# A change to a kernel

A Trainium2 kernel in Tile. Each change is traced through the code before it is run; then its result is given, and at the end why.

## The inputs

From the reference program:

~~~python
D_MODEL = 1024
BATCH = 1
SEQ = 256
DEPTH = 2
F32 = jnp.float32
GRID_W = 64
CTX_LEN = 256
EPS = 1e-6
LRU_WIDTH = D_MODEL // 2
LRU_BLOCKS = 8
LRU_BLOCK = LRU_WIDTH // LRU_BLOCKS
LRU_C = 8.0
CONV_W = 4
CONV_PAD = (2, 1)
GLA_HEADS = 4
GLA_DK = 64
GLA_DV = 128
GLA_KEY = GLA_HEADS * GLA_DK
GLA_VAL = GLA_HEADS * GLA_DV
GLA_RANK = 16
GLA_TAU = 16.0
GLA_CHUNK = 64
MIX_WIDTH = LRU_WIDTH + GLA_VAL
EVEN_SPLITS = (LRU_WIDTH, LRU_WIDTH, GLA_KEY, GLA_KEY, GLA_VAL, GLA_VAL, GLA_RANK, GLA_RANK)
EVEN_IN = sum(EVEN_SPLITS)
ATT_HEADS = 8
KV_HEADS = 2
Q_PER_KV = ATT_HEADS // KV_HEADS
HEAD_DIM = 128
ROPE_THETA = 10000.0
Q_BLOCK = 128
QKV_SPLITS = (ATT_HEADS * HEAD_DIM, KV_HEADS * HEAD_DIM, KV_HEADS * HEAD_DIM)
QKV_WIDTH = sum(QKV_SPLITS)
N_GROUPS = 4
EXPERTS_PER_GROUP = 4
N_EXPERTS = N_GROUPS * EXPERTS_PER_GROUP
EXPERT_HIDDEN = 512
TOP_K = 2
kernel_name = "hybrid_rglru_gla_gqa_hmoe_dit"
~~~

The reference program's inputs, by name, type and shape:

~~~text
x: float32 [1, 256, 1024]
c: float32 [1, 1024]
ctx: float32 [1, 256, 1024]
c_ctx: float32 [1024]
norm1: float32 [2, 1024]
norm2: float32 [2, 1024]
w_ada: float32 [2, 1024, 6144]
b_ada: float32 [2, 6144]
ev_w_in: float32 [1, 1024, 2592]
ev_conv_w: float32 [1, 4, 512]
ev_conv_b: float32 [1, 512]
ev_lru_wa: float32 [1, 2, 8, 64, 64]
ev_lru_ba: float32 [1, 2, 512]
ev_lru_wi: float32 [1, 2, 8, 64, 64]
ev_lru_bi: float32 [1, 2, 512]
ev_lru_lam: float32 [1, 2, 512]
ev_gla_wg: float32 [1, 2, 16, 256]
ev_gla_bg: float32 [1, 2, 256]
ev_gla_norm: float32 [1, 128]
ev_w_out: float32 [1, 1024, 1024]
od_w_qkv: float32 [1, 1024, 1536]
od_q_norm: float32 [1, 128]
od_k_norm: float32 [1, 128]
od_w_o: float32 [1, 1024, 1024]
moe_wg: float32 [2, 1024, 4]
moe_bg: float32 [2, 4]
moe_we: float32 [2, 1024, 16]
moe_be: float32 [2, 16]
moe_w1: float32 [2, 16, 1024, 512]
moe_w3: float32 [2, 16, 1024, 512]
moe_w2: float32 [2, 16, 512, 1024]
~~~

## The kernel

This version passes the check below. Parts that the changes do not touch are left out, as marked.

~~~python
from contextlib import ExitStack
import numpy as np
import concourse.bass as bass
import concourse.tile as tile
from concourse import mybir
from concourse._compat import with_exitstack
from concourse.masks import make_identity
F32 = mybir.dt.float32
F32R = mybir.dt.float32r
BF16 = mybir.dt.bfloat16
I32 = mybir.dt.int32
AF = mybir.ActivationFunctionType
ALU = mybir.AluOpType
AX = mybir.AxisListType
PSUM = bass.MemoryType.PSUM
DRAM = bass.MemoryType.DRAM
P = 128
D = 1024
KD = D // P
NTOK = 512
EPS = 1e-6
NE = 16
FAR = 16384.0
HEADS = 4
CH = 64
GELU_C = 0.7978845608028654
ADA_PER = 2
ADA_GAP = 8
N_TMP0 = 6
N_WIDE = 8
# ... lines 31 to 33 left out
X4 = 1
YB = 1
B1_ = 1
ATT_LAG = 2
N_ACC = 4
N_RAW = 4
N_SPLIT = 4
@with_exitstack
def backbone(ctx, tc, I, out, dbg=None):
    nc = tc.nc
    act, dve, pool, pe, sp = nc.scalar, nc.vector, nc.gpsimd, nc.tensor, nc.sync
    const = ctx.enter_context(tc.tile_pool(name="const", bufs=1))
    rt = ctx.enter_context(tc.tile_pool(name="rt", bufs=1))
    raw_p = ctx.enter_context(tc.tile_pool(name="raw", bufs=N_RAW))
    split_p = ctx.enter_context(tc.tile_pool(name="split", bufs=N_SPLIT))
    acc_p = ctx.enter_context(tc.tile_pool(name="acc", bufs=N_ACC, space=PSUM))
    aux_p = ctx.enter_context(tc.tile_pool(name="aux", bufs=3, space=PSUM))
    ada_p = ctx.enter_context(tc.tile_pool(name="ada", bufs=1, space=PSUM))
    dram = ctx.enter_context(tc.tile_pool(name="dram", bufs=1, space=DRAM))
    def D_(name, ap):
        if dbg is not None:
            dbg(name, ap)
    def acc():
        return acc_p.tile([P, 512], F32, tag="acc", name="acc")
    def aux():
        return aux_p.tile([P, 512], F32, tag="aux", name="aux")
    order, where = [], {}
    slots = [(raw_p, "raw")] * N_RAW
    def plan(key, src):
        where[key] = len(order)
        order.append((key, src))
    def plan_unit(name, w, b):
        for h in range(2):
            plan((name, b, h), w[b, :, h * 2048:(h + 1) * 2048])
    def ada_src(l, j, k):
        return I["w_ada"][l].rearrange("(p k) n -> p k n", k=KD)[:, k, j * 2048:(j + 1) * 2048]
    loaded = {}
    state = {"next": 0, "turn": 0, "high": True}
    class Pair:
        def __init__(self, *tiles):
            self.tiles = tiles
        def __getitem__(self, key):
            a, b = key[1].start, key[1].stop
            return self.tiles[a // 1024][:, a % 1024:(b - 1) % 1024 + 1]
    def pump(end):
        while state["next"] < min(len(order), end):
# ... lines 80 to 87 left out
            elif pl is split_p:
                r = Pair(*(pl.tile([P, 1024], F32R, tag=t, name="raw").bitcast(F32) for t in ("hi", "lo")))
                for n in range(2):
                    sp.dma_start(r.tiles[n], src[:, n * 1024:(n + 1) * 1024])
            else:
                r = pl.tile([P, 2048], F32, tag=tag, name="raw")
# ... lines 94 to 97 left out
    def feed(key):
        state["fed"] = where[key]
        pump(state["fed"] + len(slots))
        return loaded.pop(key)
    def more_slots(pl, n):
        slots[state["turn"]:state["turn"]] = [(pl, "raw")] * n
        pump(state["fed"] + 1 + len(slots))
# ... lines 105 to 116 left out
    def plan_ada(n):
        for a in ada_left[:n]:
            plan(("ada", *a), ada_src(*a))
        del ada_left[:n]
    plan_ada(ADA_GAP)
    def w13(n, l, e, h):
        w = I[("w1", "w3")[n]][l, e].rearrange("(p k) n -> p (k n)", k=KD)
        plan((n, l, e, h), w[:, h * 2048:(h + 1) * 2048])
    def w2_(l, e, h):
        w = I["w2"][l, e].rearrange("(p k) n -> p (k n)", k=4)
        plan((2, l, e, h), w[:, h * 2048:(h + 1) * 2048])
# ... lines 128 to 150 left out
    ident = const.tile([P, P], F32, name="ident")
    make_identity(nc, ident)
    cv = const.tile([P, KD, 2], F32, name="cv")
    sp.dma_start(cv, I["cvec"])
    n1c = const.tile([P, 2, KD], F32, name="n1c")
    sp.dma_start(n1c, I["n1c"])
    mod = [const.tile([P, 512], F32, name=f"mod{l}") for l in range(2)]
    for l in range(2):
        sp.dma_start(mod[l], I["bada"][l])
    cT = const.tile([P, KD, 42], F32, name="cT")
    pool.memset(cT, 0.0)
    ce = const.tile([P, KD, 2], F32, name="ce")
# ... lines 163 to 166 left out
    half_neg = const.tile([P, 16], F32, name="half_neg")
    pool.memset(half_neg, -0.5)
    def rsqrt(dst, ssum, n, scale):
        v = const.tile([P, n], F32, tag="rs_v", name="rs_v", bufs=3)
        dve.tensor_scalar(v, ssum, scale, EPS, op0=ALU.mult, op1=ALU.add)
        rsqrt_of(dst, v, n)
    def rsqrt_of(dst, v, n):
        t = const.tile([P, n], F32, tag="rs_t", name="rs_t", bufs=3)
        pool.tensor_tensor(dst, v, half_neg[:, 0:n], op=ALU.pow)
        dve.tensor_tensor(t, dst, dst, op=ALU.mult)
        dve.scalar_tensor_tensor(t, t, -0.5, v, op0=ALU.mult, op1=ALU.mult)
        dve.scalar_tensor_tensor(dst, t, 1.5, dst, op0=ALU.add, op1=ALU.mult)
    ada_ps = {}
    def ada_step(l, j, k):
        if k == 0:
            ada_ps["ps"] = ada_p.tile([P, 512], F32, tag="ada", name="ada")
        ps, b = ada_ps["ps"], 3 * l + j
        r = feed(("ada", l, j, k))
        for c in range(4):
            pe.matmul(ps[32 * c:32 * c + 32, :], cT[:, k, 10 - 2 * b:42 - 2 * b], r[:, c * 512:(c + 1) * 512],
                      start=(k == 0), stop=(k == KD - 1))
        if k == KD - 1:
            dve.tensor_tensor(mod[l], ps, mod[l], op=ALU.add)
    ada_todo = [(l, j, k) for l in range(2) for j in range(3) for k in range(KD)]
    def ada_go(n):
        for _ in range(min(n, len(ada_todo))):
            ada_step(*ada_todo.pop(0))
    def ada_cols(l):
# ... lines 195 to 199 left out
        A1 = const.tile([P, KD, 2], F32, name=f"A1{l}")
        B1 = const.tile([P, KD, 2], F32, name=f"B1{l}")
# ... lines 202 to 207 left out
    def rows(alloc, i, b, m, c, row_alloc=None):
        t = alloc("modc")
        pool.dma_start(t.rearrange("(c r) n -> c r n", r=32)[c:c + 2, 0, :],
                       m.rearrange("(c r) n -> c r n", r=32)[c:c + 2, 2 * b + i, :])
        out_ = []
        for h in range(2):
            r = (row_alloc or alloc)("row")
            pool.partition_broadcast(r, t[32 * (c + h):32 * (c + h) + 1, :])
            out_.append(r)
        return out_
    def rows_pe(alloc, i, b, m, c):
        out_ = []
        for h in range(2):
            ps, r = aux(), alloc("row")
            n = 32 * (c + h) + 2 * b + i
            pe.matmul(ps, ident[:, n:n + 1].to_broadcast([P, P]), m, start=True, stop=True)
            act.activation(r, ps, AF.Copy)
            out_.append(r)
        return out_
    def carve(wide):
        left = []
        def take(name):
            if not left:
                w = wide(name)
                left.extend(w[:, m, :] for m in range(4))
            return left.pop(0)
        return take
    def scale2(alloc, l):
        n2 = alloc("n2")
        sp.dma_start(n2, I["n2rows"][l])
        dve.scalar_tensor_tensor(n2, mod[l], 1.0, n2, op0=ALU.add, op1=ALU.mult)
        return n2
    def split(src, on_act=True):
        hi = split_p.tile([P, 1024], F32R, tag="hi", name="whi")
        lo = split_p.tile([P, 1024], F32R, tag="lo", name="wlo")
        with ExitStack() as high:
            if state["high"]:
                high.enter_context(tc.high_priority())
            if on_act:
                act.activation(hi, src, AF.Copy)
            else:
                dve.tensor_copy(hi, src)
            dve.tensor_tensor(lo, src, hi.bitcast(F32), op=ALU.subtract)
        return hi, lo
    def mm3(ps, a, b, first, last):
        pe.matmul(ps, a[0], b[0], start=first, stop=False)
        pe.matmul(ps, a[0], b[1], start=False, stop=False)
        pe.matmul(ps, a[1], b[0], start=False, stop=last)
    pending = []
    def flush():
        todo = list(pending)
        pending.clear()
        for f in todo:
            f()
    def unit_cols(name, b, hT, done, tokens_still, tiles=range(4), halves=(0, 1), after=None, on_act=True,
                  by_tile=False):
# ... lines 264 to 298 left out
    xres = const.tile([P, 4, D], F32, name="xres")
    def norm_T(hp, wide):
        ss = const.tile([P, 4], F32, name="ss1")
        rs = const.tile([P, 4], F32, name="rs1")
        hhi = hp.tile([P, KD, NTOK], F32R, tag="hhi", name="hhi")
        hlo = hp.tile([P, KD, NTOK], F32R, tag="hlo", name="hlo")
        for t in range(4):
            jk = split_p.tile([P, D], F32R, tag="hi", name="jk")
            act.activation(jk, xres[:, t, :], AF.Square, accum_out=ss[:, t:t + 1])
            rsqrt(rs[:, t:t + 1], ss[:, t:t + 1], 1, 1.0 / D)
        for t in range(4):
            dve.tensor_scalar(xres[:, t, :], xres[:, t, :], rs[:, t:t + 1], None, op0=ALU.mult)
        xts = []
        for k in range(KD):
            ps = aux()
            for t in range(4):
                pe.transpose(ps[:, t * P:(t + 1) * P], xres[:, t, k * P:(k + 1) * P], ident)
            if k % 4 == 0:
                xw = wide("xw")
# ... lines 318 to 329 left out
    rwt = rt.tile([P, 2, KD, 20], F32, name="rwt")
    rbt = rt.tile([P, 2, 20], F32, name="rbt")
    pri = rt.tile([P, 4], F32, name="pri")
    tri = rt.tile([P, 2, P], BF16, name="tri")
    iota = rt.tile([P, P], F32, name="iota")
    tid = rt.tile([P, 4], F32, name="tid")
    def load_router():
        sp.dma_start(rwt, I["rw"])
        sp.dma_start(rbt, I["rb"])
        sp.dma_start(pri, I["pri"])
        sp.dma_start(iota, I["iota"])
        sp.dma_start(tid, I["tid"])
        pool.memset(tri, 1.0)
        pool.affine_select(tri[:, 0, :], tri[:, 0, :], pattern=[[1, P]], compare_op=ALU.is_gt, fill=0.0,
                           base=0, channel_multiplier=-1)
    h2d = {l: dram.tile([(4, 2)[l] * P, D], F32, name=f"h2d{l}") for l in range(2)}
    yd = {l: dram.tile([2 * (4, 2)[l] * P, D], F32, name=f"yd{l}") for l in range(2)}
    def fetch_moe(l, d4, t, NT):
        ys = d4("ya"), d4("yb")
        for k, y in enumerate(ys):
            sp.dma_start(y, yd[l][(k * NT + t) * P:(k * NT + t + 1) * P, :])
        return ys
    def add_moe(l, ys, t, NT, g2):
        ya, yb = ys
        pool.tensor_tensor(ya, ya, yb, op=ALU.add)
        for n in range(2):
            sl = slice(n * 512, (n + 1) * 512)
            x = xres[:, 4 - NT + t, sl]
            dve.tensor_tensor(ya[:, sl], ya[:, sl], g2[n], op=ALU.mult)
            dve.tensor_tensor(x, x, ya[:, sl], op=ALU.add)
    class Route:
        pass
    ssq = rt.tile([P, 4, 2], F32, name="ssq")
    def square(t, n, jk):
        act.activation(jk, xres[:, t, n * 512:(n + 1) * 512], AF.Square, accum_out=ssq[:, t, n:n + 1])
        if n == 0:
            dve.tensor_scalar(ssq[:, t, 0:1], ssq[:, t, 0:1], 1.0 / D, EPS, op0=ALU.mult, op1=ALU.add)
        else:
            dve.scalar_tensor_tensor(ssq[:, t, 1:2], ssq[:, t, 1:2], 1.0 / D, ssq[:, t, 0:1],
                                     op0=ALU.mult, op1=ALU.add)
    def mod2(l, wide, tmp, streams):
        n2 = scale2(tmp, l)
        A2, B2 = {}, {}
        cut = carve(wide) if wide else tmp
        for i in streams:
            A2[i] = rows(tmp, i, 3 * l + 2, n2, 0, cut)
        for i in streams:
            B2[i] = rows(tmp, i, 3 * l + 1, mod[l], 2, cut)
        return A2, B2
    def route(l, NT, tmp, stream, h2_of, AB):
        R = Route()
        t0 = 4 - NT
        A2, B2 = AB
        pl = ada_p.tile([P, 512], F32, tag="ada", name="pl") if l else acc()
        R.h2 = {}
        def tile_(t):
            i = stream(t)
            x = xres[:, t0 + t, :]
            rs = rt.tile([P, 1], F32, tag=f"r2{t}", name="r2")
            rsqrt_of(rs, ssq[:, t0 + t, 1:2], 1)
            h2 = R.h2[t] = h2_of(t)
            hv = h2.rearrange("q (k p) -> q p k", k=KD)
            for n in range(2):
                a = tmp("xa2")
# ... lines 394 to 396 left out
            if l == 0:
                sp.dma_start(h2d[l][t * P:(t + 1) * P, :], h2)
        def logits(t):
            h2 = R.h2[t]
            for hf in range(2):
                ps = aux()
                for kk in range(4):
                    k = 4 * hf + kk
                    pe.transpose(ps[:, kk * P:(kk + 1) * P], h2[:, k * P:(k + 1) * P], ident)
                hT = tmp("h2T")
                act.activation(hT, ps, AF.Copy)
                for kk in range(4):
                    pe.matmul(pl[:, t * 20:(t + 1) * 20], hT[:, kk * P:(kk + 1) * P], rwt[:, l, 4 * hf + kk, :],
                              start=(hf + kk == 0), stop=(4 * hf + kk == 7))
        R.tile, R.logits = tile_, logits
        R.finish = lambda: route_end(R, l, NT, pl)
        return R
    def route_end(R, l, NT, pl):
        NTK = NT * P
        def st(name, *shape):
            return rt.tile([P, NT, *shape], F32, tag=name, name=name)
# ... lines 418 to 421 left out
        def bc(a, n=4):
            return a.to_broadcast([P, NT, n])
        def first_max(x, nm):
            m, eq, km, oh = st(nm + "m", 1), st(nm + "e", 4), st(nm + "k", 1), st(nm + "o", 4)
            dve.tensor_reduce(m, x, axis=AX.X, op=ALU.max)
            dve.tensor_tensor(eq, x, bc(m), op=ALU.is_equal)
            dve.tensor_tensor(eq, eq, pri3, op=ALU.mult)
            dve.tensor_reduce(km, eq, axis=AX.X, op=ALU.max)
            dve.tensor_tensor(oh, pri3, bc(km), op=ALU.is_equal)
            return m, oh
        gm, go = first_max(lg[:, :, 0:4], "g")
        ex, gs, es, tm = st("ex", 4), st("gs", 1), st("es", 4), st("tm", 4, 4)
# ... lines 434 to 443 left out
        M = [st(f"M{k}", 4, 4) for k in range(2)]
# ... lines 445 to 448 left out
        M = [m.rearrange("p t g e -> p t (g e)") for m in M]
        Mb = rt.tile([P, NT, NE], BF16, tag="Mb", name="Mb")
# ... lines 451 to 467 left out
        cnt = rt.tile([P, 1], F32, tag="cnt", name="cnt")
        R.cnt = rt.tile([P, 1], I32, tag="cnti", name="cnti")
        dve.tensor_reduce(cnt, pp[:, 64:64 + NE], axis=AX.X, op=ALU.max)
        dve.tensor_copy(R.cnt, cnt)
        def prepare():
            tp_ = st("tp_", NE)
            R.pk = [st(f"pk{k}", 1) for k in range(2)]
            R.vals = []
            for k in range(2):
                dve.tensor_tensor(tp_, M[k], pos, op=ALU.mult)
                dve.tensor_reduce(R.pk[k], tp_, axis=AX.X, op=ALU.add)
                v = rt.tile([P, NT, 3, NE], F32, tag=f"vals{k}", name=f"vals{k}")
                row = rt.tile([P, NT], F32, tag=f"dst{k}", name=f"dst{k}")
                dve.tensor_scalar(row, tid[:, 0:NT], float(k * NTK), None, op0=ALU.add)
                for n, s in enumerate((tid[:, 0:NT], row, wq[k].rearrange("p t o -> p (t o)"))):
                    dve.tensor_tensor(v[:, :, n, :], M[k], s.unsqueeze(2).to_broadcast([P, NT, NE]), op=ALU.mult)
                R.vals.append(v)
        def tables(base, nm):
            ps = aux()
            for n in range(2 * NT):
                t, k = n // 2, n % 2
                oh = rt.tile([P, P], F32, tag="oh", name="oh", bufs=2)
                dve.tensor_scalar(oh, iota, float(base), R.pk[k][:, t, :], op0=ALU.add, op1=ALU.is_equal)
                pe.matmul(ps[:, 0:48], oh, R.vals[k][:, t].rearrange("p a e -> p (a e)"),
                          start=(n == 0), stop=(n == 2 * NT - 1))
            w = rt.tile([P, NE], F32, tag=nm + "w", name=nm + "w")
            ix = rt.tile([P, 2 * NE], I32, tag=nm + "i", name=nm + "i")
            far = rt.tile([P, 2 * NE], F32, tag=nm + "f", name=nm + "f")
            dve.tensor_scalar(far, ps[:, 0:32], 0.0, FAR, op0=ALU.is_equal, op1=ALU.mult)
            dve.scalar_tensor_tensor(far, ps[:, 0:32], -1.0, far, op0=ALU.add, op1=ALU.add)
            dve.tensor_copy(ix, far)
            dve.tensor_copy(w, ps[:, 32:48])
            return ix, w
        R.M, R.pos, R.wq, R.prepare, R.tables = M, pos, wq, prepare, tables
        return R
    def gather(l, dst, idx):
        n = h2d[l].shape[0]
        pool.indirect_dma_start(out=dst, out_offset=None, in_=h2d[l],
                                in_offset=bass.IndirectOffsetOnAxis(ap=idx, axis=0),
                                bounds_check=n - 1, oob_is_err=False)
    def scatter(l, idx, src):
        n = yd[l].shape[0]
        pool.indirect_dma_start(out=yd[l], out_offset=bass.IndirectOffsetOnAxis(ap=idx, axis=0),
                                in_=src, in_offset=None, bounds_check=n - 1, oob_is_err=False)
    def spare(l, wk, d4, e, jx, jw, nb=2):
        ci = wk.tile([P, 2], I32, tag="ci", name="ci")
        cw = wk.tile([P, 1], F32, tag="cw", name="cw")
        dve.tensor_copy(ci[:, 0:1], jx[:, bass.ds(e, 1)])
        dve.tensor_copy(ci[:, 1:2], jx[:, bass.ds(e + NE, 1)])
        dve.tensor_copy(cw, jw[:, bass.ds(e, 1)])
        xg = d4("xgv")
        pool.memset(xg, 0.0)
        gather(l, xg, ci[:, 0:1])
        xT = d4("xTv")
        for hf in range(2):
            ps = aux()
            for kk in range(4):
                k = 4 * hf + kk
                pe.transpose(ps[:, kk * P:(kk + 1) * P], xg[:, k * P:(k + 1) * P], ident)
            act.activation(xT[:, hf * 512:(hf + 1) * 512], ps, AF.Copy)
        he = wk.tile([P, 4, P], F32, tag="he", name="hev", bufs=nb)
        for m in range(4):
            ps = aux()
            for n, w in enumerate((I["w1"], I["w3"])):
                wt = d4("wv")
                src = w[l, bass.ds(e, 1)].rearrange("o (p k) n -> (o p) k n", k=KD)
                sp.dma_start(wt.rearrange("p (k n) -> p k n", k=KD), src[:, :, m * P:(m + 1) * P])
                for k in range(KD):
                    pe.matmul(ps[:, n * P:(n + 1) * P], xT[:, k * P:(k + 1) * P], wt[:, k * P:(k + 1) * P],
                              start=(k == 0), stop=(k == KD - 1))
            sl = wk.tile([P, 512], F32, tag="sl", name="slv", bufs=nb)
            act.activation(sl[:, 0:P], ps[:, 0:P], AF.Silu)
            dve.tensor_tensor(he[:, m, :], sl[:, 0:P], ps[:, P:2 * P], op=ALU.mult)
        ps = aux()
        for k in range(4):
            pe.transpose(ps[:, k * P:(k + 1) * P], he[:, k, :], ident)
        hT = wk.tile([P, 512], F32, tag="sl", name="hTv", bufs=nb)
        act.activation(hT, ps, AF.Copy)
        y = d4("yv")
        for m in range(4):
            wt = d4("wv")
            src = I["w2"][l, bass.ds(e, 1)].rearrange("o (k p) n -> (o p) k n", p=P)
            sp.dma_start(wt.rearrange("p (k n) -> p k n", k=4), src[:, :, m * 256:(m + 1) * 256])
            ps = aux()
            for k in range(4):
                pe.matmul(ps[:, 0:256], hT[:, k * P:(k + 1) * P], wt[:, k * 256:(k + 1) * 256],
                          start=(k == 0), stop=(k == 3))
            act.activation(y[:, m * 256:(m + 1) * 256], ps[:, 0:256], AF.Copy, scale=cw)
        scatter(l, ci[:, 1:2], y)
    for t in range(4):
        src = I["ctx"] if t < 2 else I["x"]
        sp.dma_start(xres[:, t, :], src[(t % 2) * P:(t % 2 + 1) * P, :])
    pa = ExitStack()
    hp = pa.enter_context(tc.tile_pool(name="hp", bufs=1))
    tp = pa.enter_context(tc.tile_pool(name="tp", bufs=N_TMP0))
    wp = pa.enter_context(tc.tile_pool(name="wp", bufs=N_WIDE))
    def tmp(name="t"):
        return tp.tile([P, 512], F32, tag="t", name=name)
    def wide(name="w"):
        return wp.tile([P, 4, 512], F32, tag="w", name=name)
    hT = norm_T(hp, wide)
    pcol = const.tile([P, 4, 12], F32, name="pcol")
# ... lines 570 to 572 left out
    hb = const.tile([P, 4, 4], F32, name="hb")
    dve.tensor_scalar(hb, pcol[:, :, 5:9], 0.5, None, op0=ALU.mult)
    lam = pcol[:, :, 9:11]
    sp4, nsp4, e_, w_, w2s, s_ = (const.tile([P, 4, 2], F32, name=f"lam{n}") for n in range(6))
# ... lines 577 to 592 left out
    def take_xa(m, ps):
        act.activation(xa[:, m, :], ps, AF.Copy)
        v, o = (x[:, m, :].rearrange("p (s n) -> p s n", s=2) for x in (xa, u))
        dve.tensor_scalar(o, v, pcol[:, m, 2:3], pcol[:, m, 4:5], op0=ALU.mult, op1=ALU.add)
        for j in (0, 1, 3):
            a, b = max(0, 2 - j), 256 - max(0, j - 2)
            dve.scalar_tensor_tensor(o[:, :, a:b], v[:, :, a + j - 2:b + j - 2], pcol[:, m, j:j + 1], o[:, :, a:b],
                                     op0=ALU.mult, op1=ALU.add)
    hsum = {}
    def lru(d):
        th, a, b, q = (wide(n) for n in ("th", "a", "b", "q"))
        for m in range(4):
# ... lines 605 to 612 left out
            dve.scalar_tensor_tensor(b[:, m, :], b[:, m, :], 1.0, u[:, m, :], op0=ALU.add, op1=ALU.mult)
            pool.tensor_tensor(q[:, m, :], a[:, m, :], a[:, m, :], op=ALU.mult)
            dve.scalar_tensor_tensor(q[:, m, :], q[:, m, :], 1.0, th[:, m, :], op0=ALU.add, op1=ALU.mult)
        act.activation(q, q, AF.Sqrt, scale=0.25)
        for m in range(4):
            h, am, bm = th[:, m, :], a[:, m, :], b[:, m, :]
            (pool if m % 2 else dve).tensor_tensor(bm, bm, q[:, m, :], op=ALU.mult)
            if d == 0:
                dve.tensor_tensor_scan(h, am, bm, 0.0, op0=ALU.mult, op1=ALU.add)
            else:
                for s, init in ((0, 0.0), (256, h[:, 0:1])):
                    sl = slice(s, s + 256)
                    dve.tensor_tensor_scan(h[:, sl][:, ::-1], am[:, sl][:, ::-1], bm[:, sl][:, ::-1],
                                           init, op0=ALU.mult, op1=ALU.add)
                pool.tensor_tensor(hsum[0][:, m, :], hsum[0][:, m, :], h, op=ALU.add)
        if d == 0:
            hsum[0] = th
    unit_cols("w_in", 0, hT, take_xa, False)
    gbc = const.tile([P, 2, 2], F32, name="gbc")
    sp.dma_start(gbc, I["gbc"])
    gnb = const.tile([P, P], F32, name="gnb")
    sp.dma_start(gnb, I["gnb"])
    msk = const.tile([P, 2, P], I32, name="msk")
    sp.dma_start(msk, I["gmask"])
    wlr = hp.tile([P, KD, 32], F32, name="wlr")
# ... lines 638 to 641 left out
    zero = tmp("zero")
    pool.memset(zero, 0.0)
    for n in range(2):
        act.dma_start(yd[0][n * NTOK:(n + 1) * NTOK, :].rearrange("(p r) (c n) -> p (r c) n", p=P, n=512),
                     zero.unsqueeze(1).to_broadcast([P, 8, 512]))
    qk = wide("qk")
    def take_qk(m, ps):
        with tc.high_priority():
            act.activation(qk[:, m, :], ps, AF.Copy)
    unit_cols("w_in", 1, hT, take_qk, False, after=lambda: ada_go(ADA_PER))
    lru(1)
    plr = aux()
# ... lines 654 to 672 left out
    for d in range(2):
        smk.append(tmp("smk"))
        pool.memset(smk[d], 1.0)
        pool.memset(smk[d].rearrange("p (c i) -> p c i", i=CH)[:, :, (0, CH - 1)[d]:(1, CH)[d]], 0.0)
    for n in range(4):
        r = slice(None) if n < 2 else slice(None, None, -1)
# ... lines 679 to 682 left out
    dec = const.tile([P, 4, 8], F32, name="dec")
    for d in range(2):
# ... lines 685 to 692 left out
        act.activation(kg[:, dd, :], g[:, dd, :], AF.Exp, scale=-1.0 / 16)
        pool.tensor_tensor(kg[:, dd, :], kg[:, dd, :], qk[:, 2:4, :], op=ALU.mult)
        act.activation(qg[:, dd, :], g[:, dd, :], AF.Exp, scale=1.0 / 16)
        dve.scalar_tensor_tensor(qg[:, dd, :], qg[:, dd, :], 0.125, qk[:, 0:2, :], op0=ALU.mult, op1=ALU.mult)
    vt = wide("v")
    def take_v(m, ps):
        with tc.high_priority():
            act.activation(vt[:, m, :], ps, AF.Copy)
    unit_cols("w_in", 2, hT, take_v, True, after=lambda: ada_go(ADA_PER))
    kdT = wide("kdT")
    for n in range(4):
# ... lines 704 to 707 left out
    S = {}
    for d in range(2):
        seq = list(range(8)) if d == 0 else [3, 2, 1, 0, 7, 6, 5, 4]
        for ct in range(2):
            n4 = 2 * d + ct
            dsb = [aux(), aux()]
            for c in seq[:-1]:
                pr, t = c % 2, c // 2
                row = slice(pr * CH, (pr + 1) * CH)
                for hp_ in range(2):
                    h = 2 * ct + hp_
                    pe.matmul(dsb[pr][hp_ * CH:(hp_ + 1) * CH, t * P:(t + 1) * P],
                              kdT[row, n4, t * P + hp_ * CH:t * P + (hp_ + 1) * CH],
                              vt[row, t, h * P:(h + 1) * P], start=True, stop=True)
            st = xres[:, n4, :].rearrange("p (c e) -> p c e", c=8)
            for n, c in enumerate(seq[:-1]):
                nx = seq[n + 1]
# ... lines 725 to 732 left out
    def take_r(m, ps):
        th = sg[:, m, :]
        act.activation(th, ps, AF.Tanh, scale=0.5)
        dve.scalar_tensor_tensor(th, th, 1.0, ps, op0=ALU.add, op1=ALU.mult)
        th3 = th.rearrange("p (h e) -> p h e", h=4)
        dve.scalar_tensor_tensor(th3, th3, 0.5, gnb.unsqueeze(1).to_broadcast([P, 4, P]),
                                 op0=ALU.mult, op1=ALU.mult)
    unit_cols("w_in", 3, hT, take_r, True, after=lambda: ada_go(ADA_PER))
    oss = const.tile([P, 16], F32, name="oss")
    ors = const.tile([P, 16], F32, name="ors")
    ob = wide("ob")
    half = [slice(pr * CH, (pr + 1) * CH) for pr in range(2)]
    for tpr in range(2):
        at = {}
        for d in range(2):
            ps = [aux(), aux()]
            for ti in range(2):
                tok = slice((2 * tpr + ti) * P, (2 * tpr + ti + 1) * P)
                for ct in range(2):
                    for pr, row in enumerate(half):
                        pe.matmul(ps[pr][:, (2 * ti + ct) * P:(2 * ti + ct + 1) * P],
                                  kg[row, 2 * d + ct, tok], qg[row, 2 * d + ct, tok], start=True, stop=True)
            for pr in range(2):
                a = at[d, pr] = tmp("at")
                pool.memset(a, 0.0)
                dve.copy_predicated(a.rearrange("p (n i) -> p n i", n=4),
                                    msk[:, d:d + 1, :].to_broadcast([P, 4, P]),
                                    ps[pr].rearrange("p (n i) -> p n i", n=4))
        ps = [aux(), aux()]
        for ti in range(2):
            t = 2 * tpr + ti
            for ct in range(2):
# ... lines 765 to 770 left out
                for cp in range(2):
                    c = 2 * t + cp
                    dirs = [d for d in range(2) if c != (0, 3)[d]]
                    for d in dirs:
                        for pr, row in enumerate(half):
                            pe.matmul(ps[pr][half[cp], reg], qg[row, 2 * d + ct, c * CH:(c + 1) * CH],
                                      S[d, ct][row, c, :], start=False, stop=(d == dirs[-1]))
        for pr in range(2):
            o, jk = ob[:, 2 * tpr + pr, :], tmp("jk")
# ... lines 780 to 786 left out
    mhi = hp.tile([P, KD, NTOK], F32R, tag="hhi", name="mhi")
    mlo = hp.tile([P, KD, NTOK], F32R, tag="hlo", name="mlo")
# ... lines 789 to 798 left out
    def take_ga(m, ps):
        x2, x3 = tmp("ga2"), tmp("ga3")
        act.activation(x2, ps, AF.Square)
        dve.tensor_scalar(x2, x2, 0.044715, 1.0, op0=ALU.mult, op1=ALU.add)
        dve.tensor_tensor(x3, x2, ps, op=ALU.mult)
        act.activation(x3, x3, AF.Tanh, scale=GELU_C)
        dve.scalar_tensor_tensor(x3, x3, 1.0, ps, op0=ALU.add, op1=ALU.mult)
        dve.scalar_tensor_tensor(ya[:, m, :], x3, 0.5, ya[:, m, :], op0=ALU.mult, op1=ALU.mult)
    unit_cols("w_in", 4, hT, take_ga, False, after=lambda: ada_go(ADA_PER))
    for b in range(4):
        ps = aux()
# ... lines 810 to 817 left out
    for t in range(4):
        src = I["ctx"] if t < 2 else I["x"]
        pool.dma_start(xres[:, t, :], src[(t % 2) * P:(t % 2 + 1) * P, :])
    cut = carve(wide)
    g1 = [rows(tmp, i, 1, mod[0], 0, cut) for i in range(2)]
    AB = mod2(0, wide, tmp, (0, 1))
    h2x = {}
    def h2_of(t):
        if t % 2 == 0:
            h2x[t // 2] = wide("h2x").rearrange("p m n -> p (m n)").rearrange("p (t d) -> p t d", t=2)
        return h2x[t // 2][:, t % 2, :]
    for n in range(2):
        if n == 1:
            R = route(0, 4, tmp, lambda t: int(t < 2), h2_of, AB)
        def add_res(t, ps, n=n):
            y = tmp("y")
            sl = slice(n * 512, (n + 1) * 512)
            dve.tensor_tensor(y, ps, g1[int(t < 2)][n], op=ALU.mult)
            dve.tensor_tensor(xres[:, t, sl], xres[:, t, sl], y, op=ALU.add)
            square(t, n, y)
            if n == 1:
                R.tile(t)
                pending.append(lambda: R.logits(t))
        unit_cols("w_out", n, (mhi, mlo), add_res, True, halves=(1, 0), by_tile=(n == 1))
    ada_go(ADA_GAP)
    flush()
    for t in range(4):
        D_(f"x1{t}", xres[:, t, :])
    R.finish()
    pa.close()
    raw2_p = ctx.enter_context(tc.tile_pool(name="raw2", bufs=N_RAW2, side="right", reuse_waits="tile"))
    more_slots(raw2_p, N_RAW2)
    pm = ExitStack()
    wk = pm.enter_context(tc.tile_pool(name="wk", bufs=2, reuse_waits="tile"))
    def d4(name):
        return wk.tile([P, D], F32, tag="d4", name=name, bufs=9)
    R.prepare()
    ix, wgt = R.tables(0, "t0")
    def rowt(name):
        return wk.tile([P, 512], F32, tag="g2", name=name, bufs=4)
    xs, hs = {}, {}
    y_junk = [wk.tile([P, 512], F32, name=f"jk{n}", bufs=1) for n in range(2)]
    def prep_x(e):
        xg = d4("xg")
        if e < 5:
            pool.memset(xg, 0.0)
        gather(0, xg, ix[:, e:e + 1])
        xh = wk.tile([P, KD, P], F32R, tag="xh", name="xh")
        xl = wk.tile([P, KD, P], F32R, tag="xl", name="xl")
# ... lines 867 to 875 left out
    def hidden(e, n, h):
        if h == 0:
            hs[e, n] = acc()
        raw = feed((n, 0, e, h))
        xh, xl = xs[e]
        for q in range(2):
            wh, wl = split(raw[:, q * 1024:(q + 1) * 1024])
            for kk in range(2):
                k = 4 * h + 2 * q + kk
                mm3(hs[e, n], (xh[:, k, :], xl[:, k, :]), [x[:, kk * 512:(kk + 1) * 512] for x in (wh, wl)],
                    k == 0, k == KD - 1)
    state["high"] = False
    back = wk.tile([P, 512], F32, name="back", bufs=1)
    def last_tokens():
        v = [rt.tile([P, 4, 1], F32, tag=f"lt{n}", name="lt") for n in range(4)]
# ... lines 891 to 899 left out
        for t in range(4):
            ow = rt.tile([P, P], F32, tag="oh", name="ow", bufs=2)
# ... lines 902 to 905 left out
    prep_x(1)
    rv = nc.values_load(R.cnt[0:1, 0:1], min_val=0, max_val=NTOK)
    with tc.If(rv > P):
        for base in range(P, NTOK, P):
            jx, jw = R.tables(base, "tv")
            with tc.For_i(0, NE, 1) as e:
                spare(0, wk, d4, e, jx, jw)
    hidden(0, 0, 0)
    for e in range(NE):
        hidden(e, 0, 1)
        state["high"] = True
        sl = wk.tile([P, 512], F32, tag="sl", name="sl")
        act.activation(sl, hs[e, 0], AF.Silu)
        hidden(e, 1, 0)
        if e == NE - 1:
            parts = [fetch_moe(0, d4, t, 4) for t in range(4)]
        hidden(e, 1, 1)
        he = wk.tile([P, 4, P], F32, tag="he", name="he")
        dve.tensor_tensor(he.rearrange("q k p -> q p k"), sl.rearrange("q (p k) -> q p k", k=4),
                          hs[e, 1].rearrange("q (p k) -> q p k", k=4), op=ALU.mult)
        ps = aux()
        for k in range(4):
            pe.transpose(ps[:, k * P:(k + 1) * P], he[:, k, :], ident)
        hh = wk.tile([P, 512], F32R, tag="hh", name="hh")
        hl = wk.tile([P, 512], F32R, tag="hl", name="hl")
# ... lines 931 to 934 left out
        py = [acc(), acc()]
        for h in range(2):
            raw = feed((2, 0, e, h))
            for q in range(2):
# ... lines 939 to 941 left out
                for n in range(2):
                    ws = slice(n * 512, (n + 1) * 512)
                    mm3(py[n], (hh[:, ks], hl[:, ks]), (wh[:, ws], wl[:, ws]), k == 0, k == 3)
        if e + 2 < NE:
            prep_x(e + 2)
# ... lines 947 to 949 left out
        if e == 4:
            g2 = [rows_pe(rowt, i, 2, mod[0], 2) for i in range(2)]
        if e < NE - 1:
            y = d4("y")
            for n in range(2):
                act.activation(y[:, n * 512:(n + 1) * 512], py[n], AF.Copy, scale=wgt[:, e:e + 1])
            scatter(0, ix[:, NE + e:NE + e + 1], y)
    for t in range(4):
        add_moe(0, parts[t], t, 4, g2[int(t < 2)])
    for i, tiles in ((1, (0, 1)), (0, (2, 3))):
        y = d4("yl")
        for n in range(2):
            dve.tensor_tensor(y[:, n * 512:(n + 1) * 512], py[n], g2[i][n], op=ALU.mult)
        for t in tiles:
            for n in range(2):
                sl = slice(n * 512, (n + 1) * 512)
                ps = (acc, aux)[n]()
                pe.matmul(ps, back[:, t * P:(t + 1) * P], y[:, sl], start=True, stop=True)
                dve.tensor_tensor(xres[:, t, sl], xres[:, t, sl], ps, op=ALU.add)
                square(t, n, y_junk[n])
    ada_go(KD)
    pm.close()
    for t in range(4):
        D_(f"x2{t}", xres[:, t, :])
    pb = ExitStack()
    hp1 = pb.enter_context(tc.tile_pool(name="hp1", bufs=1, reuse_waits="tile"))
    px = ExitStack()
    xp = px.enter_context(tc.tile_pool(name="xn", bufs=4, reuse_waits="tile"))
    rope = hp1.tile([P, 2, 2, 64], F32, name="rope")
    act.dma_start(rope, I["rope"])
    qkn = hp1.tile([P, 2, P], F32, name="qkn")
    act.dma_start(qkn, I["qkn"])
    raw3_p = ctx.enter_context(tc.tile_pool(name="raw3", bufs=2, side="right", reuse_waits="tile"))
    hs1 = [[pl.tile([P, KD, 256], F32R, tag=(t, "raw")[n], name="h1") for n, pl in enumerate((hp1, raw3_p))]
           for t in ("hhi", "hlo")]
    A1, B1 = A1B1
    for s, tiles in ((1, (0, 1)), (0, (2, 3))):
        xn = {}
        for t in tiles:
            rs = rt.tile([P, 1], F32, tag=f"r1{t}", name="r1")
            rsqrt_of(rs, ssq[:, t, 1:2], 1)
            xn[t] = xp.tile([P, D], F32, tag="xn", name="xn")
            dve.tensor_scalar(xn[t], xres[:, t, :], rs, None, op0=ALU.mult)
        for k2 in range(0, KD, 2):
            ps = aux()
# ... lines 995 to 998 left out
            for k in (k2, k2 + 1):
                v = xp.tile([P, 256], F32, tag="v", name="v")
# ... lines 1001 to 1006 left out
        def __init__(self, tiles):
            self.tiles = tiles
        def __getitem__(self, key):
            _, k, t = key
            return self.tiles[t.start // 256][:, k, t.start % 256:(t.stop - 1) % 256 + 1]
    hT = [Tokens(x) for x in hs1]
    px.close()
    tp1 = pb.enter_context(tc.tile_pool(name="tp1", bufs=N_TMP1, reuse_waits="tile"))
    def tmp1(name="t"):
        return tp1.tile([P, 512], F32, tag="t", name=name)
    def heads(raw, w, n, t):
        hs_ = hp1.tile([P, n], F32, tag="hs", name="hs", bufs=4)
        rs = hp1.tile([P, n], F32, tag="hr", name="hr", bufs=4)
# ... lines 1020 to 1036 left out
        dve.tensor_tensor(a4[:, :, 1, :], x1, si, op=ALU.mult)
        pool.tensor_tensor(b4[:, :, 0, :], x2, si, op=ALU.mult)
        pool.tensor_tensor(b4[:, :, 1, :], x2, co, op=ALU.mult)
        dve.tensor_tensor(z4[:, :, 0, :], a4[:, :, 0, :], b4[:, :, 0, :], op=ALU.subtract)
        dve.tensor_tensor(z4[:, :, 1, :], a4[:, :, 1, :], b4[:, :, 1, :], op=ALU.add)
        return z
    kT = hp1.tile([P, 2, 512], F32, name="kT")
    vv = hp1.tile([P, 4, 256], F32, name="vv")
    def take_kv(t, ps):
        act.activation(vv[:, t, :], ps[:, 256:512], AF.Copy)
        z = heads(ps[:, 0:256], 1, 2, t)
        def turn():
            pt = aux()
            for g in range(2):
                pe.transpose(pt[:, g * P:(g + 1) * P], z[:, g * P:(g + 1) * P], ident)
            act.activation(kT[:, :, t * P:(t + 1) * P], pt[:, 0:256].rearrange("p (g n) -> p g n", g=2), AF.Copy)
        pending.append(turn)
    unit_cols("w_qkv", 2, hT, take_kv, True, by_tile=True)
    qT = {}
    def take_q(b):
        def f(t, ps):
            z = heads(ps, 0, 4, t)
            def turn():
                pt = aux()
                for h in range(4):
                    pe.transpose(pt[:, h * P:(h + 1) * P], z[:, h * P:(h + 1) * P], ident)
                qT[b, t] = hp1.tile([P, 512], F32, name=f"qT{b}{t}")
                act.activation(qT[b, t], pt, AF.Copy)
            pending.append(turn)
        return f
    for b in range(2):
# ... lines 1068 to 1071 left out
    ohi = hp1.tile([P, KD, 256], F32R, tag="hhi", name="ohi")
    olo = hp1.tile([P, KD, 256], F32R, tag="hlo", name="olo")
    SC = float(P) ** -0.5
    prob, pT = {}, {}
    def scores(h, t):
        ps = acc()
        pe.matmul(ps, qT[h // 4, t][:, (h % 4) * P:(h % 4 + 1) * P], kT[:, h // 4, :], start=True, stop=True)
        mx = hp1.tile([P, 1], F32, tag="mx", name="mx", bufs=4)
        sm = hp1.tile([P, 1], F32, tag="sm", name="sm", bufs=4)
        dve.tensor_reduce(mx, ps, axis=AX.X, op=ALU.max)
        dve.tensor_scalar(mx, mx, -SC, None, op0=ALU.mult)
        p = prob[h, t] = tmp1("p")
        act.activation(p, ps, AF.Exp, scale=SC, bias=mx, accum_out=sm)
        dve.reciprocal(sm, sm)
        dve.tensor_scalar(p, p, sm, None, op0=ALU.mult)
    def values(h, t):
        g, p = h // 4, prob.pop((h, t))
        pt = aux()
        for k in range(4):
# ... lines 1091 to 1096 left out
        if t == 3:
            def out_():
                po = acc()
                q = pT.pop(h)
                for k in range(4):
                    pe.matmul(po[:, 0:256], vv[:, k, g * P:(g + 1) * P], q[k // 2][:, (k % 2) * 256:(k % 2 + 1) * 256],
                              start=(k == 0), stop=(k == 3))
                act.activation(ohi[:, h, :], po[:, 0:256], AF.Copy)
                dve.tensor_tensor(olo[:, h, :], po[:, 0:256], ohi[:, h, :].bitcast(F32), op=ALU.subtract)
            pending.append(out_)
    items = [(h, t) for h in range(8) for t in (2, 3)]
    for n in range(ATT_LAG):
        scores(*items[n])
    for n, it in enumerate(items):
        if n + ATT_LAG < len(items):
            scores(*items[n + ATT_LAG])
        flush()
        values(*it)
        ada_go(1)
        if n == KD:
            g1 = rows(tmp1, 0, 4, mod[1], 0)
            AB = mod2(1, None, tmp1, (0,))
    flush()
    for n in range(2):
        if n == 1:
            R = route(1, 2, tmp1, lambda t: 0, lambda t: xres[:, t, :], AB)
        def add_res1(t, ps, n=n):
            y = tmp1("y")
            x = xres[:, 2 + t, n * 512:(n + 1) * 512]
            dve.tensor_tensor(y, ps, g1[n], op=ALU.mult)
            dve.tensor_tensor(x, x, y, op=ALU.add)
            square(2 + t, n, y)
            if n == 1:
                R.tile(t)
                pending.append(lambda: R.logits(t))
        unit_cols("w_o", n, (ohi, olo), add_res1, True, (0, 1), by_tile=True)
    flush()
    R.finish()
    pb.close()
    raw4_p = ctx.enter_context(tc.tile_pool(name="raw4", bufs=N_RAW4, side="right", reuse_waits="tile"))
    more_slots(raw4_p, N_RAW4)
    more_slots(split_p, N_SPLIT)
    pm = ExitStack()
    wk0 = pm.enter_context(tc.tile_pool(name="wk0", bufs=1, reuse_waits="tile"))
    HC = P // 2
    def rowt1(name):
        return wk0.tile([P, 512], F32, tag="g2", name=name, bufs=2)
    h2s = [wk0.tile([P, 2, D], F32R, name=f"h2{n}") for n in ("hi", "lo")]
    for t in range(2):
        act.activation(h2s[0][:, t, :], R.h2[t], AF.Copy)
        pool.tensor_tensor(h2s[1][:, t, :], R.h2[t], h2s[0][:, t, :].bitcast(F32), op=ALU.subtract)
    rv = nc.values_load(R.cnt[0:1, 0:1], min_val=0, max_val=2 * P)
    with tc.If(rv > HC):
        ws = ExitStack()
        wk = ws.enter_context(tc.tile_pool(name="wks", bufs=2, reuse_waits="tile"))
        def d4b(name):
            return wk.tile([P, D], F32, tag="d4", name=name, bufs=4)
        z = d4b("z")
        pool.memset(z, 0.0)
        for t in range(4):
            pool.dma_start(yd[1][t * P:(t + 1) * P, :], z)
        for t in range(2):
            pool.dma_start(h2d[1][t * P:(t + 1) * P, :], R.h2[t])
        R.prepare()
        for base in range(HC, 2 * P, P):
            jx, jw = R.tables(base, "tv")
            with tc.For_i(0, NE, 1) as e:
                spare(1, wk, d4b, e, jx, jw)
        g2 = rows_pe(lambda name: wk.tile([P, 512], F32, tag=("he", "sl")[name == "row"], name=name), 0, 5, mod[1], 2)
        for t in range(2):
            add_moe(1, fetch_moe(1, d4b, t, 2), t, 2, g2)
        ws.close()
    wk = pm.enter_context(tc.tile_pool(name="wk1", bufs=1, reuse_waits="tile"))
    slots[state["turn"]:state["turn"]] = [(xres[:, 0:2, :].rearrange("p t d -> p (t d)"), "")]
    mt = rt.tile([P, 2, NE], F32, name="mt")
    pm_ = rt.tile([P, 2, NE], F32, name="pm_")
    wt = rt.tile([P, 2, NE], F32, name="wt")
    tw = rt.tile([P, 2, NE], F32, name="tw")
    dve.tensor_tensor(mt, R.M[0], R.M[1], op=ALU.add)
    dve.scalar_tensor_tensor(pm_, R.pos, 1.0, mt, op0=ALU.add, op1=ALU.mult)
    dve.tensor_scalar(pm_, pm_, -1.0, None, op0=ALU.add)
    for k in range(2):
        dst = wt if k == 0 else tw
        dve.tensor_tensor(dst, R.M[k], R.wq[k].to_broadcast([P, 2, NE]), op=ALU.mult)
    dve.tensor_tensor(wt, wt, tw, op=ALU.add)
    xT, OH = {}, {}
    def gather_quad(q, bank):
        x = wk.tile([P, KD, 2 * P], F32, tag="x4", name="x4", bufs=X4)
        es = slice(4 * q, 4 * q + 4)
        oh = OH[q] = wk.tile([P, 2, 4, HC], F32R, tag="oh", name="oh")
        for t in range(2):
            dve.tensor_tensor(oh[:, t], iota[:, 0:HC].unsqueeze(1).to_broadcast([P, 4, HC]),
                              pm_[:, t, es].unsqueeze(2).to_broadcast([P, 4, HC]), op=ALU.is_equal)
        for k2 in range(0, KD, 2):
            ps = bank()
            for k in (k2, k2 + 1):
                for t in range(2):
                    for n in range(2):
                        pe.matmul(ps[:, (k - k2) * 256:(k - k2 + 1) * 256], h2s[n][:, t, k * P:(k + 1) * P],
                                  oh[:, t].rearrange("p e s -> p (e s)"), start=(t + n == 0), stop=(t + n == 2))
            act.activation(x[:, k2:k2 + 2, :].rearrange("p k n -> p (k n)"), ps, AF.Copy)
        for o in range(2):
            xT[2 * q + o] = x[:, :, o * P:(o + 1) * P]
    def weigh_pair(p):
        ow, es = wk.tile([P, 2, 2, HC], F32, tag="ow", name="ow", bufs=2), slice(2 * p, 2 * p + 2)
        for t in range(2):
            pool.tensor_tensor(ow[:, t], OH[p // 2][:, t, 2 * (p % 2):2 * (p % 2) + 2, :].bitcast(F32),
                               wt[:, t, es].unsqueeze(2).to_broadcast([P, 2, HC]), op=ALU.mult)
        return ow
    def bank1():
        return ada_p.tile([P, 512], F32, tag="ada", name="gat")
    gather_quad(0, acc)
    total = [[acc() for n in range(2)] for t in range(2)]
    def both(ps, p, lhsT, raws, sl, first, last):
        for o in range(2):
            pe.matmul(ps[o * HC:(o + 1) * HC, :], lhsT[:, o * HC:(o + 1) * HC], raws[o][:, sl], start=first, stop=last)
    for p in range(NE // 2):
        ow = weigh_pair(p)
        ps_ = [aux(), aux()]
        for n in range(2):
            for h in range(2):
                raws = [feed((n, 1, 2 * p + o, h)) for o in range(2)]
                for kk in range(4):
                    k = 4 * h + kk
                    both(ps_[n], p, xT[p][:, k, :], raws, slice(kk * 512, (kk + 1) * 512), k == 0, k == KD - 1)
        sl = wk.tile([P, 512], F32, tag="sl", name="sl", bufs=B1_)
        act.activation(sl, ps_[0], AF.Silu)
        he = wk.tile([P, 4, P], F32, tag="he", name="he", bufs=B1_)
        dve.tensor_tensor(he.rearrange("q k p -> q p k"), sl.rearrange("q (p k) -> q p k", k=4),
                          ps_[1].rearrange("q (p k) -> q p k", k=4), op=ALU.mult)
        ps = ada_p.tile([P, 512], F32, tag="ada", name="heT")
        for k in range(4):
            pe.transpose(ps[:, k * P:(k + 1) * P], he[:, k, :], ident)
        hT_ = wk.tile([P, 512], F32, tag="hT", name="hT", bufs=B1_)
        act.activation(hT_, ps, AF.Copy)
        ps = ada_p.tile([P, 512], F32, tag="ada", name="cT")
        for t in range(2):
            pe.transpose(ps[:, t * P:(t + 1) * P], ow[:, t].rearrange("p e s -> p (e s)"), ident)
        ct_ = wk.tile([P, 256], F32, tag="ct", name="ct")
        act.activation(ct_, ps[:, 0:256], AF.Copy)
        if p % 2 and p + 1 < NE // 2:
            gather_quad((p + 1) // 2, bank1)
        if p == 4:
            g2 = rows_pe(rowt1, 0, 5, mod[1], 2)
        py = [aux(), aux()]
        for h in range(2):
            raws = [feed((2, 1, 2 * p + o, h)) for o in range(2)]
            for n in range(2):
                for kk in range(2):
                    k = 2 * h + kk
                    both(py[n], p, hT_[:, k * P:(k + 1) * P], raws,
                         slice(kk * D + n * 512, kk * D + (n + 1) * 512), k == 0, k == 3)
        y = wk.tile([P, D], F32, tag="y", name="y", bufs=YB)
        for n in range(2):
            dve.tensor_copy(y[:, n * 512:(n + 1) * 512], py[n])
        for n in range(2):
            for t in range(2):
                pe.matmul(total[t][n], ct_[:, t * P:(t + 1) * P], y[:, n * 512:(n + 1) * 512],
                          start=(p == 0), stop=(p == NE // 2 - 1))
    for n in range(2):
        for t in range(2):
            sl = slice(n * 512, (n + 1) * 512)
            y = wk.tile([P, 512], F32, tag=("sl", "he")[t], name="yo")
            x = xres[:, 2 + t, sl]
            dve.tensor_tensor(y, total[t][n], g2[n], op=ALU.mult)
            pool.tensor_tensor(x, x, y, op=ALU.add)
            sp.dma_start(out[0, t * P:(t + 1) * P, sl], x)
    pm.close()
_OUT_SHAPE = (1, 256, 1024)
def _layout(i):
# ... lines 1267 to 1283 left out
    def units(w, cols):
        w = w.reshape(KD, P, -1).transpose(1, 0, 2)
        return np.stack([w[:, :, c:c + 512].reshape(P, KD * 512) for c in cols])
# ... lines 1287 to 1317 left out
    same = j // CH == q // CH
# ... lines 1319 to 1331 left out
def kernel(**inputs):
    import concourse.bacc as bacc
    from concourse.bass_utils import run_bass_kernel_spmd
    feeds = _layout({k: np.asarray(v) for k, v in inputs.items()})
    nc = bacc.Bacc("TRN2", target_bir_lowering=False, num_devices=1)
    aps = {k: nc.dram_tensor(f"in_{k}_dram", v.shape, mybir.dt.from_np(v.dtype), kind="ExternalInput").ap()
           for k, v in feeds.items()}
    out = nc.dram_tensor("out_0_dram", _OUT_SHAPE, F32, kind="ExternalOutput").ap()
    with tile.TileContext(nc) as tc:
        backbone(tc, aps, out)
    r = run_bass_kernel_spmd(nc, [{f"in_{k}_dram": v for k, v in feeds.items()}], core_ids=[0])
    return r.results[0]["out_0_dram"]
~~~

## The check

Each version is built for the chip and then run in the instruction-level simulator with its race detector on. The run must end, and the outputs must be finite and agree with the reference within bounds. A version can fail by a data race, a semaphore race, a deadlock, NaN or inf, wrong values, a read of memory that it has not written, or a refusal by the build. The simulator fills memory that was never written with NaN and refuses most reads of bytes that still belong to an earlier tile. Tile gives a tile its slot at its first write; tiles of one tag take their slots in the order in which the code first writes them, while other ready work may be reordered; a deadlock over slots is found when the kernel is built.

## Change 1, to the kernel above

~~~diff
--- before.py
+++ after.py
@@ -1140,34 +1140,11 @@
     wk0 = pm.enter_context(tc.tile_pool(name="wk0", bufs=1, reuse_waits="tile"))
     HC = P // 2
     def rowt1(name):
-        return wk0.tile([P, 512], F32, tag="g2", name=name, bufs=2)
+        return wk.tile([P, 512], F32, tag="g2", name=name, bufs=2)
     h2s = [wk0.tile([P, 2, D], F32R, name=f"h2{n}") for n in ("hi", "lo")]
     for t in range(2):
         act.activation(h2s[0][:, t, :], R.h2[t], AF.Copy)
         pool.tensor_tensor(h2s[1][:, t, :], R.h2[t], h2s[0][:, t, :].bitcast(F32), op=ALU.subtract)
-    rv = nc.values_load(R.cnt[0:1, 0:1], min_val=0, max_val=2 * P)
-    with tc.If(rv > HC):
-        ws = ExitStack()
-        wk = ws.enter_context(tc.tile_pool(name="wks", bufs=2, reuse_waits="tile"))
-        def d4b(name):
-            return wk.tile([P, D], F32, tag="d4", name=name, bufs=4)
-        z = d4b("z")
-        pool.memset(z, 0.0)
-        for t in range(4):
-            pool.dma_start(yd[1][t * P:(t + 1) * P, :], z)
-        for t in range(2):
-            pool.dma_start(h2d[1][t * P:(t + 1) * P, :], R.h2[t])
-        R.prepare()
-        for base in range(HC, 2 * P, P):
-            jx, jw = R.tables(base, "tv")
-            with tc.For_i(0, NE, 1) as e:
-                spare(1, wk, d4b, e, jx, jw)
-        g2 = rows_pe(lambda name: wk.tile([P, 512], F32, tag=("he", "sl")[name == "row"], name=name), 0, 5, mod[1], 2)
-        for t in range(2):
-            add_moe(1, fetch_moe(1, d4b, t, 2), t, 2, g2)
-        ws.close()
-    wk = pm.enter_context(tc.tile_pool(name="wk1", bufs=1, reuse_waits="tile"))
-    slots[state["turn"]:state["turn"]] = [(xres[:, 0:2, :].rearrange("p t d -> p (t d)"), "")]
     mt = rt.tile([P, 2, NE], F32, name="mt")
     pm_ = rt.tile([P, 2, NE], F32, name="pm_")
     wt = rt.tile([P, 2, NE], F32, name="wt")
@@ -1181,9 +1158,9 @@
     dve.tensor_tensor(wt, wt, tw, op=ALU.add)
     xT, OH = {}, {}
     def gather_quad(q, bank):
-        x = wk.tile([P, KD, 2 * P], F32, tag="x4", name="x4", bufs=X4)
+        x = wk0.tile([P, KD, 2 * P], F32, tag="x4", name="x4")
         es = slice(4 * q, 4 * q + 4)
-        oh = OH[q] = wk.tile([P, 2, 4, HC], F32R, tag="oh", name="oh")
+        oh = OH[q] = wk0.tile([P, 2, 4, HC], F32R, tag="oh", name="oh", bufs=2)
         for t in range(2):
             dve.tensor_tensor(oh[:, t], iota[:, 0:HC].unsqueeze(1).to_broadcast([P, 4, HC]),
                               pm_[:, t, es].unsqueeze(2).to_broadcast([P, 4, HC]), op=ALU.is_equal)
@@ -1207,6 +1184,29 @@
         return ada_p.tile([P, 512], F32, tag="ada", name="gat")
     gather_quad(0, acc)
     total = [[acc() for n in range(2)] for t in range(2)]
+    rv = nc.values_load(R.cnt[0:1, 0:1], min_val=0, max_val=2 * P)
+    with tc.If(rv > HC):
+        ws = ExitStack()
+        wk = ws.enter_context(tc.tile_pool(name="wks", bufs=1, reuse_waits="tile"))
+        def d4b(name):
+            return wk.tile([P, D], F32, tag="d4", name=name, bufs=3)
+        z = d4b("z")
+        pool.memset(z, 0.0)
+        for t in range(4):
+            pool.dma_start(yd[1][t * P:(t + 1) * P, :], z)
+        for t in range(2):
+            pool.dma_start(h2d[1][t * P:(t + 1) * P, :], R.h2[t])
+        R.prepare()
+        for base in range(HC, 2 * P, P):
+            jx, jw = R.tables(base, "tv")
+            with tc.For_i(0, NE, 1) as e:
+                spare(1, wk, d4b, e, jx, jw, 1)
+        g2 = rows_pe(lambda name: wk.tile([P, 512], F32, tag="d4" , name=name, bufs=3), 0, 5, mod[1], 2)
+        for t in range(2):
+            add_moe(1, fetch_moe(1, d4b, t, 2), t, 2, g2)
+        ws.close()
+    wk = pm.enter_context(tc.tile_pool(name="wk1", bufs=1, reuse_waits="tile"))
+    slots[state["turn"]:state["turn"]] = [(xres[:, 0:2, :].rearrange("p t d -> p (t d)"), "")]
     def both(ps, p, lhsT, raws, sl, first, last):
         for o in range(2):
             pe.matmul(ps[o * HC:(o + 1) * HC, :], lhsT[:, o * HC:(o + 1) * HC], raws[o][:, sl], start=first, stop=last)
~~~

### Trace

1. The diff, hunk by hunk.
 - `rowt1`: the tile of tag "g2" ([P,512], bufs=2) moves from `wk0` to whatever `wk` names at call time.
 - The whole `tc.If(rv > HC)` block, the opening of `wk1` and the `slots[...]` insertion leave their old place after `h2s`.
 - `gather_quad`: "x4" moves to `wk0` with that pool's bufs=1, and "oh" moves to `wk0` with bufs=2.
 - The If block, `wk1` and the `slots` insertion return after `gather_quad(0, acc)` and `total`. Pool "wks" has bufs=1 (was 2), `d4b` has bufs=3 (was 4), `spare` gets nb=1, and the two rows of `g2` take tag "d4" with bufs=3 (they were one or both of "he" and "sl").

2. `rowt1` and the name `wk`. The only call of `rowt1` is `rows_pe(rowt1, 0, 5, mod[1], 2)` at p == 4. `wk` is a local of `backbone`, looked up when the function runs. By then the last assignment is `wk = pm.enter_context(... name="wk1" ...)`, and that pool is open until `pm.close()`. The rows are written by `act.activation(r, ps, AF.Copy)` and read in the final loop. `gather_quad(0, acc)` now runs before `wk1` exists, but its two tiles name `wk0`, which is open. Names resolve.

3. Inputs of the early `gather_quad(0, acc)`. It reads `iota`, `pm_` and `h2s`. `pm_` comes from `R.pos`, `R.M[0]` and `R.M[1]`, which are read above the block and were made in `R.finish()`. `wt` uses `R.wq`, also set there. `R.prepare()` stays in the If and writes `R.pk` and `R.vals`; neither is used by `gather_quad`. Does `add_moe` inside the If alter what the gather reads? It writes `xres[:, 4 - NT + t, sl]` = `xres[:, 2 + t]`, while the gather reads the `h2s` copies. Those copies are taken from `R.h2[t]` before either, so values match whichever side runs first.

4. The h2d store against `add_moe`: `pool.dma_start(h2d[1][...], R.h2[t])` reads `xres[:, 2 + t]`, and `add_moe` writes it afterwards. Both are tracked accesses of one tile, and the order in code is kept from the old version.

5. PSUM. `gather_quad(0, acc)` takes four acc tiles (k2 = 0, 2, 4, 6), each evacuated by the ACT copy into `x`. `total` names four more, whose first write is the `pe.matmul(total[t][n], ...)` at p = 0. N_ACC = 4, so total tile 0 reuses the slot of gather tile 0, already copied out. The If uses only `aux()` (3 slots): `tables`, `spare`, `rows_pe`. In `spare` each aux tile is read by ACT or DVE before long, and at most one or two are live. `total` is not written before the If, so it holds no bank across it. That count closes.

6. Tile lifetimes in `wk0`. "x4" at bufs=1: `xT[0]`, `xT[1]` are read at p = 0 and 1, then `gather_quad(1, bank1)` is called at p = 1 after the feeds of w1/w3. X4 = 1 before, so the depth is unchanged. "oh" at bufs=2: OH[0] is read by `weigh_pair(0)` and `weigh_pair(1)`, and OH[1] is written later in p = 1. Two slots exceed what was given before; no hold-up.

7. Space. `wk0` was h2s 2 x 8192 plus g2 4096 = 20480 bytes. It is now h2s 16384 + x4 8192 + oh 2 x 2048 = 28672. "wks" was d4 16384 + he 4096 + sl 4096 + ci/cw 128 (padded) = 24704. It is now 12288 + 2048 + 2048 + 64 = 16448. Sums: 45184 before, 45120 now. With `wk1`: now g2 4096, ow 2 x 1024, sl, he and hT 2048 each, ct 1024, y 4096 = 17408, sum 46080. The old peak was 45184. The growth is 896 bytes; N_RAW4 is in an omitted line, so the whole total cannot be formed. Small growth, left there.

8. `spare` with three d4 slots and nb=1. In order: xg, xT, then wv eight times, then y with wv four times. xg is live until its transposes; xT is written from them, so two are live. Then xT + wv + wv fill three. After m = 3, xT is released once its last matmul is done. y + wv + wv is three. Neither `y` nor a wv waits on a later tile. "sl" with one slot: slv for m = 0 is read by the DVE multiply into `he[:, 0, :]`, then slv for m = 1; hTv takes the slot after m = 3. he is a single tile per trip. ci and cw: the gather reads ci first and the scatter reads it last, within one trip. The `z` tile is released by its four DMAs. So `spare` runs on its slots for e = 0, a middle e and e = 15, for base 64 and base 192.

9. The combination after the loops. The lines are:
 `g2 = rows_pe(lambda name: wk.tile([P, 512], F32, tag="d4" , name=name, bufs=3), 0, 5, mod[1], 2)`
 and `add_moe(1, fetch_moe(1, d4b, t, 2), t, 2, g2)`.
 `rows_pe` runs h = 0 and 1, each `r = alloc("row")` written by the ACT copy: slots 1 and 2 of tag "d4" (tiles of one tag share the slots, sized to the largest). For t = 0, `fetch_moe` has `ys = d4("ya"), d4("yb")`: ya's first write, `sp.dma_start(y, yd[l][...])`, takes slot 3. yb's first write is a fourth tile of tag "d4" with three slots.

10. Can any of the three be released before yb is written? Row 0 and row 1 are read by `dve.tensor_tensor(ya[:, sl], ya[:, sl], g2[n], op=ALU.mult)` for n = 0, 1, at t = 0 and again at t = 1. A release waits on every accessor. The t = 0 multiply follows `pool.tensor_tensor(ya, ya, yb, op=ALU.add)`, which reads yb. ya itself is read by that add as well. So yb waits for row 0, row 1 or ya; each of them waits for an instruction that needs yb. The cycle is closed.

11. Does some other order avoid it? First writes within a tag follow the code: row, row, ya, yb. Any other order would still need all four live at the pool add or at the multiply. Did the old version have it? There the rows took tags "he" or "sl" and d4 had four slots, so ya and yb never competed with them. Whether rv exceeds 64 at run time does not matter: slots are assigned at build for the block's instructions.

12. Remaining place: the `slots[...]` insertion of `xres[:, 0:2, :]` now comes after the If and after `gather_quad(0, acc)`. No `feed` lies between, and the next `feed` is at p = 0. `state["turn"]` is the same. The body of `pump` is partly left out, but its inputs here do not change.

13. Weighing. The certain fault is the four simultaneously live tiles of tag "d4" over three slots, on every schedule. The space growth of 896 bytes is the only competitor for an earlier refusal, and nothing printed makes it fail. The forecast is a slot deadlock found when the kernel is built, at yb for t = 0 in the If block.

Verdict before the run: it deadlocks (chance of passing: 3 in 100).

### Result

The version deadlocked.

~~~text
DeadlockException: Deadlock detected!
Tile yb_7902 (needed by I-7904, InstDMACopy from kernel.py::350) is waiting for a slot of tag 'd4' of pool 'wks' (bufs=3); all of that tag's slots are held by row_7894, row_7898, ya_7901.
If the tiles on a line above must be live at the same time, raise bufs= for their tag or give some of them another tag.
  line 1340, in kernel: with tile.TileContext(nc) as tc:
~~~

## Trying a fix

Steps 9 and 10 found it: `row_7894`, `row_7898` and `ya_7901` are the two rows and `ya` holding the three `d4` slots, and `yb_7902` is the fourth. The rows need slots outside `d4`; `he` and `sl` offer one each without more bytes.

~~~diff
--- before.py
+++ after.py
@@ -1202,5 +1202,6 @@
             with tc.For_i(0, NE, 1) as e:
                 spare(1, wk, d4b, e, jx, jw, 1)
-        g2 = rows_pe(lambda name: wk.tile([P, 512], F32, tag="d4" , name=name, bufs=3), 0, 5, mod[1], 2)
+        row_tags = ["he", "sl"]
+        g2 = rows_pe(lambda name: wk.tile([P, 512], F32, tag=row_tags.pop(0), name=name, bufs=1), 0, 5, mod[1], 2)
         for t in range(2):
             add_moe(1, fetch_moe(1, d4b, t, 2), t, 2, g2)
~~~

Each row gets its own one-slot tag, idle after `spare`. Only `ya` and `yb` then use `d4`; at t = 1 they reuse slots released by the first pair. Both rows are 2048 bytes, so `wks` stays at 16448. The remaining risk is space: `wk0` with `wk1` makes 46080 against 45184 before, and the deadlock may have hidden a refusal there. The room left is not printed. Chance of passing: 87 in 100.

The patched version passed the check.

The run confirms that the cycle over `d4` is gone and that 46080 bytes for `wk0` with `wk1` fit; the patched version was not run on a chip. The patch cures the fault for the check and gives up no part of the change but the rows' tag "d4". "need slots outside `d4`" is too strong: a fourth slot would also break the cycle. "they reuse slots released by the first pair" is half false: `ya` can take the third slot, and only `yb` needs a released one.

## Why change 1 failed

The deciding rule is that a tile gets its slot at its first write, in code order within a tag, and keeps it until its last access. The part on the first write and its order comes from the statement of the check. In the kernel before the change, both rows took tag "sl" of a pool with bufs=2, and "d4" had four slots.

On a chip. The build stops while the instructions are being ordered, so no program exists and nothing reaches a chip.

The trace in hindsight. The forecast was right, by the real cause. Steps 9 and 10 decided it.

Step 11 is false in "Any other order would still need all four live at the pool add or at the multiply". The add reads only ya and yb, and each multiply reads ya and one row, with the add already done. The four are live together because code order within the tag writes the rows first.

Step 4 is false in "reads `xres[:, 2 + t]`". The call `route(1, 2, tmp1, lambda t: 0, lambda t: xres[:, t, :], AB)` makes `R.h2[t]` the slice `xres[:, t, :]`, while `add_moe` writes `xres[:, 2 + t, sl]`. The store and the add touch different parts of `xres`, so the slip does not bear on the result.

The byte sums of step 7 recount correctly: 45184, 45120 and 46080, growth 896. The pass of the patched version settles the doubt about space and the d4 count of step 8. Step 3 in part and step 12 rest on left-out lines of `route_end` and `pump`.

To carry over. When a change lowers `bufs` of a tag or moves other tiles onto that tag, list in first-write order the tiles that a later instruction still reads or writes, and count them against the tag's slots. Here two rows plus ya and yb made four against three.
